# A change to a kernel

A Trainium2 kernel in raw Bass. Each change is traced through the code before it is run; then its result is given, and at the end why.

## The inputs

From the reference program:

~~~python
D_MODEL = 1024
BATCH = 1
SEQ = 512
DEPTH = 2
GRID_W = 64
CTX_LEN = 256
N_MIXERS = 2
N_FNET_LAYERS = (DEPTH + 1) // 2
N_RWKV_LAYERS = DEPTH // 2
N_VRES_LAYERS = N_RWKV_LAYERS - 1
FNET_GROUPS = 4
FNET_GROUP_DIM = D_MODEL // FNET_GROUPS
HEAD_SIZE = 64
N_HEADS = D_MODEL // HEAD_SIZE
D_DECAY_LORA = 64
D_AAA_LORA = 64
D_MV_LORA = 32
D_GATE_LORA = 128
N_DIRS = 2
N_EXPERTS = 16
D_EXPERT = 1024
CAPACITY_FACTOR = 2
NORM_EPS = 1e-6
LNX_EPS = 64e-5
HEAD_DIM = 64
N_GROUP_HEADS = 4
GROUP_WIDTH = N_GROUP_HEADS * HEAD_DIM
MIX_WIDTH = 4 * GROUP_WIDTH
MLA_Q_RANK = 256
MLA_KV_RANK = 128
MLA_NOPE = 64
MLA_ROPE = 32
MLA_V = 64
SWA_KV_HEADS = 2
SWA_WINDOW = 128
IDX_HEADS = 8
IDX_DIM = 32
DSA_TOPK = 256
FOX_HEADS = 4
D_FF = 4 * D_MODEL
ROPE_THETA = 10000.0
Q_BLOCK = 128
EPS = 1e-6
IN_WIDTH = sum(IN_SPLITS)
_drawn_inputs = setup_inputs
def setup_inputs(seed=0):
    out = dict(first_inputs(seed))
    for name, value in second_inputs(seed + 1).items():
        if name != "x":
            out[name + "_2"] = value
    return out
def setup_inputs(seed=0):
    import zlib
    import numpy as np
    out = dict(_drawn_inputs(seed))
    spreads = {}
    factors = {'ada_b': 3.033,
     'fnet_bo': 7.535,
     'rw_w1': 3.38,
     'rw_w2': 3.361,
     'rw_lnx_b': 8.0,
     'mla_q_norm_2': 8.0,
     'mla_kv_norm_2': 5.794,
     'swa_sinks_2': 8.0,
     'fox_b_f_2': 3.88}
    for name, (base, spread) in spreads.items():
        noise = np.random.default_rng([zlib.crc32(name.encode()), seed]).standard_normal(out[name].shape)
        drawn = base * np.exp(spread * noise) if base else spread * noise
        out[name] = __import__('jax').numpy.asarray(drawn.astype(out[name].dtype))
    for name, factor in factors.items():
        out[name] = (out[name] * factor).astype(out[name].dtype)
    return out
~~~

## The kernel

This version passes the check below. Parts that the changes do not touch are left out, as marked.

~~~python
import concourse.bass as bass
from concourse import mybir
from contextlib import ExitStack, contextmanager
import math
import numpy as np
D = 1024
KT = D // 128
NX, NC = 512, 256
NE = 16
CAPX, CAPC = 2 * NX // NE, 2 * NC // NE
FILL = CAPX + CAPC
HALF = 512
RING = 3
ADA_SLABS, FNET_SLABS, EXPERT_SLABS, RWKV_SLABS, LAYER_SLABS = 24, 4, 6, 10, 24
SLABS = ADA_SLABS + FNET_SLABS + 2 * NE * EXPERT_SLABS + RWKV_SLABS + 2 * LAYER_SLABS
WORK = 24 * 1024 + 256 + NX
LORA_SLAB = ADA_SLABS + FNET_SLABS + NE * EXPERT_SLABS + 7
CH, GC = 64, 4
# ... lines 19 to 41 left out
for _name, _w in [("cos64", 512), ("sin64", 512), ("cos32", 512), ("sin32", 512), ("rot64", 128), ("rot32", 128),
                  ("causal", 896), ("window", 896), ("upto", 896)]:
    TAB2[_name] = (_n, _n + _w)
# ... lines 45 to 52 stand in the diff
}
class Tally:
# ... lines 55 to 57 left out
    def at(self, more=0):
        v = self.n + more
# ... lines 60 to 65 stand in the diff
    def __init__(self, eng, K):
        self.eng, self.K = eng, K
        self.t = {k: Tally() for k in ("slab", "filled", "fed", "asked", "answered", "afilled", "masked", "weighted", "normalised")}
        self.bank, self.abank, self.width = 0, 0, 8
    def add(self, name):
        self.t[name].n += 1
        return 1
    def next(self, name):
        self.t[name].n += 1
        return self.t[name].at()
    def first_bank(self):
        self.bank = 0
        return self.t["filled"].at()
    def reuses(self):
        return self.bank >= self.width
    def reused(self):
        return self.t["filled"].at(1 - self.width)
    def next_bank(self):
        self.bank += 1
        return self.K.banks[(self.bank - 1) % self.width]
    def split_banks(self):
        self.bank, self.abank, self.width = 0, 0, 4
# ... lines 88 to 97 left out
        i, per = self.pair
# ... lines 99 to 104 left out
        for i, per in turn.loops:
# ... lines 106 to 111 left out
    def loop(self, name, turns):
        first = {k: t.n for k, t in self.t.items()}
        with self.eng.Fori(0, turns) as i:
            for k, t in self.t.items():
                t.loops.append((i, PER[name].get(k, 0)))
            yield i
            for k, t in self.t.items():
                t.loops.pop()
                got = t.n - first[k]
                if got and got != PER[name].get(k, 0):
                    self.K.wrong.add((name, k, got))
                if got:
                    t.n = first[k] + PER[name].get(k, 0) * turns
def build(nc, slabs_d, vecs_d, tabs1_d, tabs2_d, aux_d, x_d, ctx_d, out_d, spill_d):
# ... lines 126 to 130 left out
    with stack:
        def sb(name, shape):
            return stack.enter_context(nc.sbuf_tensor(name, shape, f32))
        def sem(name):
            return stack.enter_context(nc.semaphore(name))
        ring = [sb(f"ring{s}", [128, KT, HALF]) for s in range(RING)]
        resx, resc = sb("resx", [128, KT, NX]), sb("resc", [128, KT, NC])
        hx, hc = sb("hx", [128, KT, NX]), sb("hc", [128, KT, NC])
        vecs, tabs1 = sb("vecs_sb", [128, NVEC]), sb("tabs1_sb", [128, NTAB1])
        mod = sb("mod", [128, 2, 6, KT, 2])
        cell = sb("cell", [1, 1])[:, :]
        work = sb("work", [128, WORK])
# ... lines 143 to 148 stand in the diff
            wrong = set()
            banks = P
        K.ring = ring
        def vec(name):
            return vecs[:, VEC[name][0]:VEC[name][1]]
        def tab(name):
            return tabs1[:, TAB1[name][0]:TAB1[name][1]]
        def cut(whole, at, *shape):
            n = math.prod(shape)
            v = whole[:, at:at + n]
            if len(shape) == 2:
                v = v.rearrange("p (a b) -> p a b", a=shape[0])
            if len(shape) == 3:
                v = v.rearrange("p (a b c) -> p a b c", a=shape[0], b=shape[1])
            return v
        def flat(t):
            return t[:, :, :].rearrange("p a b -> p (a b)")
        ident, ones, headones = tab("ident"), tab("ones"), tab("headones")
# ... lines 167 to 181 left out
        htok = cut(work, 0, 6, D)
        o = 6 * D
        aff_wide, o = cut(work, o, 6, NE + 2), o + 6 * (NE + 2)
# ... lines 185 to 209 stand in the diff
        Vx, o = cut(work, o, KT, NX), o + KT * NX
        Kc, o = cut(work, o, KT, NC), o + KT * NC
# ... lines 212 to 218 left out
        NT, MT, QB, QK, BK, AM = ([] for _ in range(6))
# ... lines 220 to 242 left out
        T = MT
# ... lines 244 to 255 left out
        eye2 = tab("eye2")
# ... lines 257 to 322 left out
        PAIR_ACT += [(n_, d_, b_) for d_, b_, _ in UNITS for n_ in ("BK", "At")]
        PAIR_ACT += [("MV", d_, b_) for d_, b_, _ in UNITS]
        PAIR_ACT += [("T", d_, l_, b_) for l_ in range(1, 6) for d_, b_, _ in UNITS]
# ... lines 326 to 331 stand in the diff
        def _(sp):
            sp.dma_start(vecs[:, :], vecs_d).then_inc(tables_loaded, 16)
            sp.dma_start(tabs1[:, :], tabs1_d).then_inc(tables_loaded, 16)
            sp.dma_start(resx[:, :, :], x_d.rearrange("(k p) t -> p k t", p=128)).then_inc(tables_loaded, 16)
            sp.dma_start(resc[:, :, :], ctx_d.rearrange("(k p) t -> p k t", p=128)).then_inc(tables_loaded, 16)
            for s in range(RING):
                sp.dma_start(flat(ring[s]), slabs_d[s]).then_inc(slab_loaded[s], 16)
            rounds = SLABS // RING
            with sp.Fori(1, rounds) as i:
                for s in range(RING):
                    sp.wait_ge(slab_used, i * RING + (s - RING + 1))
                    sp.dma_start(flat(ring[s]), slabs_d[i * RING + s]).then_inc(slab_loaded[s], 16)
            for n in range(rounds * RING, SLABS):
                sp.wait_ge(slab_used, n - RING + 1)
                sp.dma_start(flat(ring[n % RING]), slabs_d[n]).then_inc(slab_loaded[n % RING], 16)
        @block.tensor
        def _(pe):
            me = Side(pe, K)
            t = me.t
            def mm(out, lhsT, rhs, k, n):
                return pe.matmul(out, lhsT, rhs, start=(k == 0), stop=(k == n - 1))
            def square_sums(parts):
                pe.wait_ge(fed, me.next("fed"))
                pe.wait_ge(drained, me.first_bank())
                for sq, n, w in parts:
                    if me.reuses():
                        pe.wait_ge(drained, me.reused())
# ... lines 359 to 362 left out
            def transposed(parts):
                if me.reuses():
                    pe.wait_ge(drained, me.reused())
# ... lines 366 to 424 left out
            for f in range(KT):
                g, half = f // 2, f % 2
                for seg, tiles in ((0, range(0, 4)), (1, range(4, 6))):
                    if me.reuses():
                        pe.wait_ge(drained, me.reused())
                    b = me.next_bank()
                    n = 0
                    for part in range(2):
                        for j, tt in enumerate(tiles):
                            at = g * 512 + part * 256 + half * 128
# ... lines 435 to 441 left out
            pe.drain().then_inc(slab_used, 2)
            pe.wait_ge(fed, me.next("fed"))
            pe.wait_ge(drained, me.first_bank())
            for _ in range(2):
# ... lines 446 to 452 stand in the diff
                pe.wait_ge(drained, me.first_bank())
                def htile(k, tt):
                    return hx[:, k, tt * 128:(tt + 1) * 128] if tt < 4 else hc[:, k, (tt - 4) * 128:(tt - 3) * 128]
                if me.reuses():
                    pe.wait_ge(drained, me.reused())
# ... lines 458 to 470 left out
                if me.reuses():
                    pe.wait_ge(drained, me.reused())
                b = me.next_bank()
                for tt in range(tiles):
                    m = pe.transpose(b[:, tt * NE:(tt + 1) * NE], slot[0:NE, tt * 128:(tt + 1) * 128], ident[0:NE, 0:NE])
# ... lines 476 to 560 stand in the diff
            lora = me.next_slab()
            for j, what, mt, ns in W_MIX:
                segs = [(256, NX)] if what in "rg" else [(256, NX), (0, NC)]
                for half in range(ns):
                    if what in "wag":
                        w, first = lora, 128 * "wag".index(what)
                    else:
                        pe.wait_ge(slab_loaded[me.slot()], me.landed())
                        w, first = me.next_slab(), 0
                    pe.wait_ge(drained, me.first_bank())
# ... lines 571 to 581 left out
                    if what not in "wav":
                        pe.drain().then_inc(slab_used, 1)
            pe.wait_ge(slab_loaded[me.slot()], me.landed())
# ... lines 585 to 587 left out
            two = (slice(0, 64), slice(64, 128))
            def heads2(out, lhsT, rhs, k=0, n=1):
                for r in two:
# ... lines 591 to 599 stand in the diff
                for _ in range(n):
                    mm(K.banks[me.bank % me.width][:, :], headones, HG, 0, 1)
            def head_sums(x):
                pe.wait_ge(drained, me.reused())
                mm(me.next_bank()[:, :], headones, x, 0, 1).then_inc(filled, me.add("filled"))
            with me.loop("pair", KT) as i:
                me.pair = (i, {"dve": PER["pair"]["filled"], "act": PER["pair"]["afilled"]})
                pe.wait_ge(fed, me.next("fed"))
                pe.wait_ge(drained, me.first_bank())
                me.split_banks()
                for a, n in ((0, NC), (NC, NX)):
                    mm(me.next_bank()[:, 0:n], headones, ksq[:, a:a + n], 0, 1).then_inc(filled, me.add("filled"))
                for d in range(2):
                    rows = two[d]
# ... lines 614 to 776 left out
            with me.loop("layer", 2):
# ... lines 778 to 838 left out
                    mm(b[:, :], tab2(f"rot{d}"), tile(tl, j), 0, 1).then_inc(filled, me.add("filled"))
# ... lines 840 to 862 left out
                            mm(b[:, 0:k1 - k0], tile(qt, qj)[rows, q], tile(kt_, kj)[rows, k0:k1], 0, 1).then_inc(filled, me.add("filled"))
# ... lines 864 to 897 left out
                for half in range(2):
                    banks = [me.next_bank() for _ in range(4)]
                    for kg in range(4):
# ... lines 901 to 907 left out
                        pe.drain().then_inc(slab_used, 1)
            square_sums([(sq2, KT, NX)])
        @block.scalar
        def _(act):
            me = Side(act, K)
            t = me.t
            def root(x):
                act.wait_ge(asked, me.next("asked"))
                act.activation(x, x, ACT.Sqrt)
                act.drain().then_inc(answered, me.add("answered"))
            act.wait_ge(tables_loaded, 64)
            act.wait_ge(fed, 1)
            act.activation(cs[:, :, 0:2], vec("c").rearrange("p (k j) -> p k j", j=2), ACT.Silu)
            act.drain().then_inc(answered, me.add("answered"))
# ... lines 922 to 940 stand in the diff
            act.dma_start(spill_d, rxf).then_inc(spilled, 16)
            for what, dst in (("w", HW), ("g", HG)):
                act.wait_ge(asked, me.next("asked"))
# ... lines 944 to 948 left out
                act.drain().then_inc(answered, me.add("answered"))
# ... lines 950 to 1034 left out
        def _(v):
            me = Side(v, K)
            t = me.t
            def pass_on():
                v.memset(cell, 0.0)
            def tt(out, a, b, op):
                v.tensor_tensor(out, a, b, op)
            def ts(out, a, s1, op0, s2=None, op1=None):
                if op1 is None:
                    v.tensor_scalar(out, a, s1, None, op0)
                else:
                    v.tensor_scalar(out, a, s1, s2, op0, op1)
            def stt(out, a, s, b, op0, op1):
                v.scalar_tensor_tensor(out, a, s, b, op0, op1)
            def bc(x, *shape):
                return x.to_broadcast(list(shape))
# ... lines 1051 to 1130 left out
            for f in range(KT):
                for res, h, n, j in (segx, segc):
                    v.wait_ge(filled, me.next("filled"))
                    b = me.next_bank()
                    ts(tmp[:, 0:n], b[:, 0:n], vec("fnet_bo")[:, f:f + 1], ALU.add, mod[:, 0, 2, f, j:j + 1], ALU.mult)
                    v.drain().then_inc(drained, 1)
                    tt(res[:, f, :], res[:, f, :], tmp[:, 0:n], ALU.add)
# ... lines 1138 to 1144 stand in the diff
                v.drain().then_inc(fed, me.add("fed"))
                me.first_bank()
# ... lines 1147 to 1154 left out
                v.drain().then_inc(asked, me.add("asked"))
                v.wait_ge(answered, me.next("answered"))
# ... lines 1157 to 1179 left out
                for a, n, cap, first in ((0, NX, CAPX, 0.0), (NX, NC, CAPC, float(CAPX)))[:1 + ctx]:
                    part = left[0:NE, a:a + n]
# ... lines 1182 to 1198 left out
                v.tensor_copy(stok[:, 0:tiles, 0:NE], b[:, 0:tiles * NE].rearrange("p (t e) -> p t e", e=NE))
                v.drain().then_inc(drained, 1)
                v.memset(aff_wide[:, :, NE:NE + 2], 0.0)
# ... lines 1202 to 1293 stand in the diff
            hxg = hx[:, :, :].rearrange("p k (r c) -> p k r c", c=64)
# ... lines 1295 to 1771 left out
def shape_tables():
# ... lines 1773 to 1795 left out
        half = d // 2
# ... lines 1797 to 1822 left out
    first = np.zeros((128, 4096))
# ... lines 1824 to 1826 left out
def lay_out(i):
# ... lines 1828 to 1830 left out
    slabs = np.zeros((SLABS, 128, 4096), f)
    n = 0
    def add(w):
        nonlocal n
        k, cols = w.shape
        for c in range(0, cols, 512):
            part = w[:, c:c + 512]
# ... lines 1838 to 1851 stand in the diff
    n += 2
# ... lines 1853 to 1865 left out
    cols = [np.arange(e - s, e) for s, e in zip(sizes, ends)]
    (acq, ackv, akr, bq, bk, bv, cq, ck, cv, cqi, cki, cw, dq, dk, dv, df) = cols
    swap = np.concatenate([np.arange(64 * h, 64 * h + 64) for h in (0, 2, 1, 3)])
    order = np.concatenate([acq, ackv, bq[swap], bk, cq, ck, cqi, dq, dk, np.tile(akr, 4), np.tile(cki, 4), bv, cv, dv, cw, df])
# ... lines 1870 to 1916 left out
~~~

## The check

Each version is built for the chip and then run in the instruction-level simulator with its race detector on. The run must end, and the outputs must be finite and agree with the reference within bounds. A version can fail by a data race, a semaphore race, a deadlock, NaN or inf, wrong values, a read of memory that it has not written, or a refusal by the build. The simulator fills memory that was never written with NaN and refuses most reads of bytes that still belong to an earlier tile.

## Change 1, to the kernel above

~~~diff
--- before.py
+++ after.py
@@ -45,8 +45,8 @@
     _n += _w
 NTAB2 = _n
 PER = {
-    "expert_ctx": dict(slab=12, filled=32, fed=7, asked=4, answered=4),
-    "expert": dict(slab=12, filled=24, fed=7, asked=4, answered=4),
+    "expert_ctx": dict(slab=12, fed=1),
+    "expert": dict(slab=12, fed=1),
     "pair": dict(slab=0, filled=95, fed=27, asked=4, answered=4, afilled=62, masked=36),
     "layer": dict(slab=24, filled=271, fed=10, asked=22, answered=21, afilled=64, weighted=16, normalised=16),
     "ada": dict(slab=3, filled=3, fed=0, asked=0, answered=0),
@@ -60,6 +60,37 @@
         for i, per in self.loops:
             v = i * per + v
         return v
+EX_PE = {
+    True: ["xs0", "xs1", "xsc", "putx", "putc", "g0", "u0", "g1", "T0", "u1", "T1", "d0", "d1",
+           "sx0", "sx1", "sx2", "sx3", "sc0", "sx4", "sx5", "sx6", "sx7", "sc1"],
+    False: ["xs0", "xs1", "putx", "g0", "u0", "g1", "T0", "u1", "T1", "d0", "d1"] + [f"sx{_f}" for _f in range(8)],
+}
+EX_DVE = {
+    True: ["xs0", "xs1", "xsc", "putx", "putc", "hid0", "hid1", "ys0", "ys1",
+           "sx0", "sx1", "sx2", "sx3", "sc0", "sx4", "sx5", "sx6", "sx7", "sc1"],
+    False: ["xs0", "xs1", "putx", "hid0", "hid1", "ys0", "ys1"] + [f"sx{_f}" for _f in range(8)],
+}
+EX_ACT = ["g0", "g1", "T0", "T1"]
+EX_BANK = {
+    True: {
+        "xs0": (0, "dve", "sx3", 1), "xs1": (1, "dve", "sc0", 1), "xsc": (2, "dve", "sc0", 1),
+        "putx": (3, "dve", "sc1", 1), "putc": (4, "dve", "sx5", 1),
+        "g0x": (5, "dve", "sx6", 1), "g0c": (6, "dve", "sx7", 1), "u0x": (7, "dve", "sc1", 1), "u0c": (0, "dve", "xs0", 0),
+        "g1x": (1, "dve", "xs1", 0), "g1c": (2, "dve", "xsc", 0), "T0x": (3, "dve", "putx", 0), "T0c": (4, "dve", "putc", 0),
+        "u1x": (5, "act", "g0", 0), "u1c": (6, "act", "g0", 0), "d0x": (7, "dve", "hid0", 0), "d0c": (0, "dve", "hid0", 0),
+        "T1x": (1, "act", "g1", 0), "T1c": (2, "act", "g1", 0), "d1x": (3, "act", "T0", 0), "d1c": (4, "act", "T0", 0),
+        "sx0": (5, "dve", "hid1", 0), "sx1": (6, "dve", "hid1", 0), "sx2": (7, "dve", "ys0", 0), "sx3": (0, "dve", "ys0", 0),
+        "sc0a": (1, "act", "T1", 0), "sc0b": (2, "act", "T1", 0), "sx4": (3, "dve", "ys1", 0), "sx5": (4, "dve", "ys1", 0),
+        "sx6": (5, "dve", "sx0", 0), "sx7": (6, "dve", "sx1", 0), "sc1a": (7, "dve", "sx2", 0), "sc1b": (3, "dve", "sx4", 0),
+    },
+    False: {
+        "xs0": (0, "dve", "ys0", 1), "xs1": (1, "act", "T1", 1), "putx": (2, "dve", "ys1", 1),
+        "g0x": (3, "dve", "sx5", 1), "u0x": (4, "dve", "sx6", 1), "g1x": (5, "dve", "sx7", 1), "T0x": (6, "dve", "sx3", 1),
+        "u1x": (7, "dve", "sx4", 1), "d0x": (0, "dve", "xs0", 0), "T1x": (1, "dve", "xs1", 0), "d1x": (2, "dve", "putx", 0),
+        "sx0": (3, "act", "g0", 0), "sx1": (4, "dve", "hid0", 0), "sx2": (5, "act", "g1", 0), "sx3": (6, "act", "T0", 0),
+        "sx4": (7, "dve", "hid1", 0), "sx5": (3, "dve", "sx0", 0), "sx6": (4, "dve", "sx1", 0), "sx7": (5, "dve", "sx2", 0),
+    },
+}
 def place_in(order, name):
     return order.index(name) + 1
 class Side:
@@ -143,6 +174,7 @@
         P = [stack.enter_context(nc.psum_tensor(f"bank{i}", [128, 512], f32)) for i in range(8)]
         slab_loaded = [sem(f"slab_loaded{s}") for s in range(RING)]
         filled_act, drained_act, masked, spilled, pe_steps, weighted, normalised = (sem(n) for n in ("filled_act", "drained_act", "masked", "spilled", "pe_steps", "weighted", "normalised"))
+        ex_filled, ex_drained, ex_drained_act = (sem(n) for n in ("ex_filled", "ex_drained", "ex_drained_act"))
         slab_used, filled, drained, fed, mix_used = (sem(n) for n in ("slab_used", "filled", "drained", "fed", "mix_used"))
         asked, answered, tables_loaded, aux_loaded, stored = (sem(n) for n in ("asked", "answered", "tables_loaded", "aux_loaded", "stored"))
         class K:
@@ -185,25 +217,26 @@
         stok, o = cut(work, o, 6, NE + 2), o + 6 * (NE + 2)
         aff = aff_wide[:, :, 0:NE]
         amax, o = cut(work, o, 6), o + 6
-        affe, o = cut(work, o, 2, 6), o + 12
         affT, o = cut(work, o, 768), o + 768
         left, o = cut(work, o, 768), o + 768
         slot, o = cut(work, o, 768), o + 768
         top8, o = cut(work, o, 8), o + 8
         pickx, o = cut(work, o, 4, 2 * CAPX), o + 8 * CAPX
         pickc, o = cut(work, o, 2, 2 * CAPC), o + 4 * CAPC
-        xtok, o = cut(work, o, D), o + D
-        ctok, o = cut(work, o, D // 2), o + D // 2
-        eselx, o = cut(work, o, 2 * CAPX), o + 2 * CAPX
-        eselc, o = cut(work, o, 2 * CAPC), o + 2 * CAPC
-        xsT, o = [cut(work, o + j * KT * 96, KT, 96) for j in range(2)], o + 2 * KT * 96
-        hid, o = [cut(work, o + j * KT * 96, KT, 96) for j in range(2)], o + 2 * KT * 96
-        gact, o = cut(work, o, 4, 96), o + 4 * 96
+        wpickx, o = cut(work, o, 4, 2 * CAPX), o + 8 * CAPX
+        wpickc, o = cut(work, o, 2, 2 * CAPC), o + 4 * CAPC
+        xsTx, o = cut(work, o, KT, 2 * CAPX), o + KT * 2 * CAPX
+        xsTc, o = cut(work, o, KT, 2 * CAPC), o + KT * 2 * CAPC
+        gactx, o = cut(work, o, 2, HALF), o + 2 * HALF
+        gactc, o = cut(work, o, 2, HALF // 2), o + HALF
+        hidx, o = cut(work, o, HALF), o + HALF
+        hidc, o = cut(work, o, HALF // 2), o + HALF // 2
+        hidTx, o = cut(work, o, KT, 2 * CAPX), o + KT * 2 * CAPX
+        hidTc, o = cut(work, o, KT, 2 * CAPC), o + KT * 2 * CAPC
         putx, o = cut(work, o, NX), o + NX
         putc, o = cut(work, o, NC), o + NC
-        gate, o = cut(work, o, 2), o + 2
         ysx, o = cut(work, o, D), o + D
-        ysc, o = cut(work, o, D), o + D
+        ysc, o = cut(work, o, 2, HALF // 2), o + HALF
         ones768, o = cut(work, o, 768), o + 768
         Rx, o = cut(work, 0, KT + 1, NX), (KT + 1) * NX
         Kx, o = cut(work, o, KT, NX), o + KT * NX
@@ -326,6 +359,18 @@
         PAIR_ACT += [("WU", d_, b_) for d_, b_, _ in UNITS]
         def mask_no(d, l, b):
             return 6 * l + 3 * d + b + 1
+        def ex_count(order, l, i, name, first=0):
+            per = {c: len(order[c]) if isinstance(order, dict) else len(order) for c in (True, False)}
+            names = order[l == 0] if isinstance(order, dict) else order
+            return i * per[l == 0] + (first + (NE // 2 * per[True] if l else 0) + place_in(names, name))
+        def ex_pe(l, i, name):
+            return ex_count(EX_PE, l, i, name)
+        def ex_dve(l, i, name):
+            return ex_count(EX_DVE, l, i, name, len(EX_DVE[True]))
+        def ex_act(l, i, name):
+            return ex_count(EX_ACT, l, i, name)
+        def ex_bank(l, name):
+            return P[EX_BANK[l == 0][name][0]]
         W_MIX = [(1, "w", 1, 1), (4, "a", 1, 1), (5, "g", 1, 1), (0, "r", 4, 2), (2, "k", 4, 2), (3, "v", 4, 2)]
         block = stack.enter_context(nc.Block())
         @block.sync
@@ -446,7 +491,6 @@
                 dense(None, [(hx, NX), (hc, NC)])
             def moe(l, ctx):
                 tiles = 6 if ctx else 4
-                S_ = CAPX + CAPC if ctx else CAPX
                 W = NX + NC * ctx
                 square_sums([(sqx, KT, NX)] + [(sqc, KT, NC)] * ctx)
                 pe.wait_ge(fed, me.next("fed"))
@@ -476,85 +520,111 @@
                 m.then_inc(filled, me.add("filled"))
                 pe.wait_ge(fed, me.next("fed"))
                 pe.wait_ge(drained, me.first_bank())
-                def bank():
-                    pe.wait_ge(drained, me.reused())
-                    return me.next_bank()
                 def slab():
                     pe.wait_ge(slab_loaded[me.slot()], me.landed())
                     return me.next_slab()
-                with me.loop("expert_ctx" if ctx else "expert", NE // 2):
-                    for half in range(2):
-                        b = bank()
-                        for tt in range(4):
-                            m = mm(b[:, :], pickx[:, tt, :], htok[:, tt, half * 512:(half + 1) * 512], tt, 4)
-                        m.then_inc(filled, me.add("filled"))
-                    if ctx:
-                        b = bank()
+                with me.loop("expert_ctx" if ctx else "expert", NE // 2) as i:
+                    def bank(name):
+                        b, engine, step, before = EX_BANK[ctx][name]
+                        if engine == "dve":
+                            pe.wait_ge(ex_drained, ex_dve(l, i - before, step))
+                        else:
+                            pe.wait_ge(ex_drained_act, ex_act(l, i - before, step))
+                        return P[b]
+                    def rows_x(b, stationary, w, k):
+                        for j in range(2):
+                            m = mm(b[64 * j:64 * j + 64, :], stationary[:, k, 64 * j:64 * j + 64], w[:, 4 * j + k % 4, :], k, KT)
+                        return m
+                    def rows_c(b, stationary, w, k):
                         for half in range(2):
-                            for tt in range(2):
-                                m = mm(b[half * 64:half * 64 + 64, :], pickc[:, tt, :], htok[:, 4 + tt, half * 512:(half + 1) * 512], tt, 2)
-                        m.then_inc(filled, me.add("filled"))
-                    b = bank()
-                    for j in range(2):
-                        for tt in range(4):
-                            out = b[0:CAPX, j:j + 1] if ctx else b[j * CAPX:(j + 1) * CAPX, 0:1]
-                            m = mm(out, pickx[:, tt, j * CAPX:(j + 1) * CAPX], affe[:, j, tt:tt + 1], tt, 4)
+                            for j in range(2):
+                                s = 64 * half + 32 * j
+                                m = mm(b[s:s + 32, 0:256], stationary[:, k, 32 * j:32 * j + 32], w[:, 4 * j + k % 4, 256 * half:256 * half + 256], k, KT)
+                        return m
+                    def first_half(bx, bcx, sx, sc):
+                        w = slab()
+                        for k in range(4):
+                            m = rows_x(bx, sx, w, k)
                         if ctx:
-                            for tt in range(2):
-                                m = mm(b[CAPX:S_, j:j + 1], pickc[:, tt, j * CAPC:(j + 1) * CAPC], affe[:, j, 4 + tt:5 + tt], tt, 2)
-                    if ctx:
-                        m = mm(b[0:2 * CAPC, NC:2 * NC], eselc[0:NE, :], slot[0:NE, NX:W], 0, 1)
-                    m.then_inc(filled, me.add("filled"))
-                    mm(bank()[:, 0:NX], eselx[0:NE, :], slot[0:NE, 0:NX], 0, 1).then_inc(filled, me.add("filled"))
-                    pe.wait_ge(fed, me.next("fed"))
-                    for half in range(2):
-                        b = bank()
+                            for k in range(4):
+                                m = rows_c(bcx, sc, w, k)
+                        m.then_inc(slab_used, 1)
+                    def second_half(bx, bcx, sx, sc):
+                        w = slab()
+                        if ctx:
+                            for k in range(4, 8):
+                                rows_c(bcx, sc, w, k)
+                        for k in range(4, 8):
+                            m = rows_x(bx, sx, w, k)
+                        m.then_inc(ex_filled, 1)
+                    def turned(h):
+                        bx = bank(f"T{h}x")
                         for q in range(4):
-                            m = pe.transpose(b[:, q * 128:(q + 1) * 128], xtok[:, half * 512 + q * 128:half * 512 + (q + 1) * 128], ident)
-                        m.then_inc(filled, me.add("filled"))
-                    if ctx:
-                        b = bank()
-                        pe.sem_inc(pe_steps)
-                        for f in range(KT):
-                            if f == 4:
-                                pe.drain()
-                            rows = slice(f // 4 * 64, f // 4 * 64 + 64)
-                            m = pe.transpose(b[:, f * 64:(f + 1) * 64], ctok[rows, f % 4 * 128:(f % 4 + 1) * 128], ident[rows, rows])
-                        m.then_inc(filled, me.add("filled"))
-                    pe.wait_ge(fed, me.next("fed"))
-                    for j in range(2):
-                        for _ in range(4):
-                            w = slab()
-                            b = bank()
-                            for m4 in range(4):
-                                for k in range(KT):
-                                    m = mm(b[:, m4 * FILL:(m4 + 1) * FILL], w[:, k, m4 * 128:(m4 + 1) * 128], xsT[j][:, k, :], k, KT)
-                            m.then_inc(filled, me.add("filled"))
-                            pe.drain().then_inc(slab_used, 1)
+                            m = mm(bx[:, q * 128:(q + 1) * 128], hidx[:, q * 128:(q + 1) * 128], ident, 0, 1)
+                        if ctx:
+                            bcx = bank(f"T{h}c")
+                            for q in range(2):
+                                m = mm(bcx[:, q * 128:(q + 1) * 128], hidc[:, q * 128:(q + 1) * 128], ident, 0, 1)
+                        m.then_inc(ex_filled, 1)
+                    pe.wait_ge(fed, me.t["fed"].at())
                     me.add("fed")
                     for half in range(2):
-                        for j in range(2):
-                            if half == 0:
-                                pe.wait_ge(fed, me.next("fed"))
-                            w = slab()
-                            if ctx or j == 0:
-                                b = bank()
-                            rows = slice(0, S_) if ctx else slice(j * CAPX, (j + 1) * CAPX)
-                            for k in range(KT):
-                                m = mm(b[rows, :], hid[j][:, k, 0:S_], w[:, k, :], k, KT)
-                            if ctx or j:
-                                m.then_inc(filled, me.add("filled"))
-                            pe.drain().then_inc(slab_used, 1)
+                        b = bank(f"xs{half}")
+                        for q in range(4):
+                            f = 4 * half + q
+                            for tt in range(4):
+                                m = mm(b[:, q * 128:(q + 1) * 128], htok[:, tt, f * 128:(f + 1) * 128], pickx[:, tt, :], tt, 4)
+                        m.then_inc(ex_filled, 1)
+                    if ctx:
+                        b = bank("xsc")
+                        for f in range(KT):
+                            for tt in range(2):
+                                m = mm(b[:, f * 64:(f + 1) * 64], htok[:, 4 + tt, f * 128:(f + 1) * 128], pickc[:, tt, :], tt, 2)
+                        m.then_inc(ex_filled, 1)
+                    b = bank("putx")
+                    for tt in range(4):
+                        m = mm(b[:, tt * 128:(tt + 1) * 128], wpickx[:, tt, :], ident, 0, 1)
+                    m.then_inc(ex_filled, 1)
+                    if ctx:
+                        b = bank("putc")
+                        for tt in range(2):
+                            for half in range(2):
+                                m = mm(b[64 * half:64 * half + 64, tt * 128:(tt + 1) * 128], wpickc[:, tt, :], ident, 0, 1)
+                        m.then_inc(ex_filled, 1)
+                    pe.wait_ge(ex_drained, ex_dve(l, i, "xsc" if ctx else "xs1"))
+                    for h in range(2):
+                        for what in "gu":
+                            if (what, h) == ("u", 1):
+                                pe.wait_ge(ex_drained, ex_dve(l, i, "hid0"))
+                                turned(0)
+                            bx = bank(f"{what}{h}x")
+                            bcx = bank(f"{what}{h}c") if ctx else None
+                            first_half(bx, bcx, xsTx, xsTc)
+                            second_half(bx, bcx, xsTx, xsTc)
+                    d0x, d0c = bank("d0x"), bank("d0c") if ctx else None
+                    pe.wait_ge(ex_drained_act, ex_act(l, i, "T0"))
+                    first_half(d0x, d0c, hidTx, hidTc)
+                    pe.wait_ge(ex_drained, ex_dve(l, i, "hid1"))
+                    turned(1)
+                    d1x, d1c = bank("d1x"), bank("d1c") if ctx else None
+                    first_half(d1x, d1c, hidTx, hidTc)
+                    pe.wait_ge(ex_drained_act, ex_act(l, i, "T1"))
+                    second_half(d0x, d0c, hidTx, hidTc)
+                    second_half(d1x, d1c, hidTx, hidTc)
+                    pe.wait_ge(ex_drained, ex_dve(l, i, "putc" if ctx else "putx"))
                     for half in range(2):
-                        pe.wait_ge(fed, me.next("fed"))
+                        pe.wait_ge(ex_drained, ex_dve(l, i, f"ys{half}"))
                         for f in range(4 * half, 4 * half + 4):
-                            mm(bank()[:, :], ysx[:, f * 128:(f + 1) * 128], putx, 0, 1).then_inc(filled, me.add("filled"))
-                            if ctx and f % 2:
-                                b = bank()
-                                for q in range(2):
-                                    m = mm(b[:, q * NC:(q + 1) * NC], ysc[0:2 * CAPC, (f - 1 + q) * 128:(f + q) * 128], putc[0:2 * CAPC, :], 0, 1)
-                                m.then_inc(filled, me.add("filled"))
-                pe.wait_ge(drained, me.first_bank())
+                            mm(bank(f"sx{f}")[:, :], ysx[:, f * 128:(f + 1) * 128], putx, 0, 1).then_inc(ex_filled, 1)
+                        if ctx:
+                            ba, bb = bank(f"sc{half}a"), bank(f"sc{half}b")
+                            for c in range(2):
+                                for q, b in ((0, ba), (1, bb)):
+                                    rows = slice(64 * q, 64 * q + 64)
+                                    m = mm(b[:, c * NC:(c + 1) * NC], ysc[rows, half, c * 128:(c + 1) * 128], putc[rows, :], 0, 1)
+                            m.then_inc(ex_filled, 1)
+                pe.wait_ge(ex_drained, ex_dve(l, NE // 2 - 1, "sc1" if ctx else "sx7"))
+                me.first_bank()
             moe(0, True)
             square_sums([(sqx, KT, NX), (sqc, KT, NC)])
             pe.wait_ge(slab_loaded[me.slot()], me.landed())
@@ -591,9 +661,7 @@
                     m = pe.matmul(out[r], lhsT[r], rhs[r], start=(k == 0), stop=(k == n - 1))
                 return m
             def turn2(out, in_):
-                lower, upper = two
-                pe.transpose(out[lower], in_[lower], eye2[lower])
-                return pe.matmul(out[upper], in_[upper], eye2[upper], start=True, stop=True)
+                return heads2(out, in_, eye2)
             def keep_warm(n):
                 if me.reuses():
                     pe.wait_ge(drained, me.reused())
@@ -922,19 +990,31 @@
             root(rstd)
             def moe(l, ctx):
                 tiles = 6 if ctx else 4
-                S_ = CAPX + CAPC if ctx else CAPX
                 root(rstd[:, 0:NX + NC * ctx])
                 act.wait_ge(asked, me.next("asked"))
                 act.activation(aff[:, 0:tiles, :], aff[:, 0:tiles, :], ACT.Exp)
                 act.drain().then_inc(answered, me.add("answered"))
-                me.first_bank()
-                with me.loop("expert_ctx" if ctx else "expert", NE // 2):
-                    me.bank += 8 if ctx else 6
-                    for _ in range(4):
-                        b, _ = me.next_bank(), me.next_bank()
-                        act.wait_ge(asked, me.next("asked"))
-                        act.activation(gact[:, :, 0:S_], b[:, 0:4 * FILL].rearrange("p (a b) -> p a b", a=4)[:, :, 0:S_], ACT.Silu)
-                        act.drain().then_inc(answered, me.add("answered"))
+                with me.loop("expert_ctx" if ctx else "expert", NE // 2) as i:
+                    def silu(h):
+                        bx = ex_bank(l, f"g{h}x")
+                        act.wait_ge(ex_filled, ex_pe(l, i, f"g{h}"))
+                        if ctx:
+                            act.activation(gactc[:, h, :], ex_bank(l, f"g{h}c")[:, 0:256], ACT.Silu).then_inc(slab_used, 1)
+                            act.activation(gactx[:, h, :], bx[:, :], ACT.Silu).then_inc(ex_drained_act, 1)
+                        else:
+                            act.activation(gactx[:, h, 0:256], bx[:, 0:256], ACT.Silu).then_inc(slab_used, 1)
+                            act.activation(gactx[:, h, 256:512], bx[:, 256:512], ACT.Silu).then_inc(ex_drained_act, 1)
+                    def turned(h):
+                        act.wait_ge(ex_filled, ex_pe(l, i, f"T{h}"))
+                        if ctx:
+                            act.activation(hidTc[:, 4 * h:4 * h + 4, :].rearrange("p (a c) n -> p c a n", a=2),
+                                           ex_bank(l, f"T{h}c")[:, 0:256].rearrange("p (c a n) -> p c a n", c=2, a=2), ACT.Copy)
+                        act.activation(hidTx[:, 4 * h:4 * h + 4, :], ex_bank(l, f"T{h}x")[:, :].rearrange("p (q n) -> p q n", q=4),
+                                       ACT.Copy).then_inc(ex_drained_act, 1)
+                    silu(0)
+                    silu(1)
+                    turned(0)
+                    turned(1)
             moe(0, True)
             root(rstd)
             act.wait_ge(asked, me.next("asked"))
@@ -1138,7 +1218,6 @@
                     v.drain()
             def moe(l, ctx):
                 tiles = 6 if ctx else 4
-                S_ = CAPX + CAPC if ctx else CAPX
                 W = NX + NC * ctx
                 segs = [segx, segc] if ctx else [segx]
                 norm(segs, [sqx, sqc], rstd, modulated(l, 1))
@@ -1202,92 +1281,69 @@
                 v.memset(stok[:, :, NE:NE + 2], -1.0)
                 v.drain()
                 def picks(first):
-                    for j in range(2):
-                        tt(pickx[:, :, j * CAPX:(j + 1) * CAPX], bc(tab("iota_row")[:, 0:CAPX].unsqueeze(1), 128, 4, CAPX),
-                           bc(stok[:, 0:4, bass.ds(first + j, 1)], 128, 4, CAPX), ALU.is_equal)
-                        if ctx:
-                            tt(pickc[:, :, j * CAPC:(j + 1) * CAPC], bc(tab("iota_row")[:, CAPX:CAPX + CAPC].unsqueeze(1), 128, 2, CAPC),
-                               bc(stok[:, 4:6, bass.ds(first + j, 1)], 128, 2, CAPC), ALU.is_equal)
-                            v.tensor_copy(eselc[0:NE, j * CAPC:(j + 1) * CAPC], bc(ident[0:NE, bass.ds(first + j, 1)], NE, CAPC))
-                        v.tensor_copy(eselx[0:NE, j * CAPX:(j + 1) * CAPX], bc(ident[0:NE, bass.ds(first + j, 1)], NE, CAPX))
-                        v.tensor_copy(affe[:, j, 0:tiles].unsqueeze(2), aff_wide[:, 0:tiles, bass.ds(first + j, 1)])
+                    e2 = bass.ds(first, 2)
+                    v.tensor_tensor(pickx.rearrange("p t (j s) -> p t j s", j=2), bc(tab("iota_row")[:, 0:CAPX].unsqueeze(1).unsqueeze(1), 128, 4, 2, CAPX),
+                                    bc(stok[:, 0:4, e2].unsqueeze(3), 128, 4, 2, CAPX), ALU.is_equal)
+                    if ctx:
+                        v.tensor_tensor(pickc.rearrange("p t (j s) -> p t j s", j=2), bc(tab("iota_row")[:, CAPX:CAPX + CAPC].unsqueeze(1).unsqueeze(1), 128, 2, 2, CAPC),
+                                        bc(stok[:, 4:6, e2].unsqueeze(3), 128, 2, 2, CAPC), ALU.is_equal)
+                    v.drain()
+                    if ctx:
+                        v.tensor_tensor(wpickc.rearrange("p t (j s) -> p t j s", j=2), pickc.rearrange("p t (j s) -> p t j s", j=2),
+                                        bc(aff_wide[:, 4:6, e2].unsqueeze(3), 128, 2, 2, CAPC), ALU.mult)
+                    return v.tensor_tensor(wpickx.rearrange("p t (j s) -> p t j s", j=2), pickx.rearrange("p t (j s) -> p t j s", j=2),
+                                           bc(aff_wide[:, 0:4, e2].unsqueeze(3), 128, 4, 2, CAPX), ALU.mult)
+                if ctx:
+                    picks(0).then_inc(ex_drained, len(EX_DVE[True]))
                     v.drain().then_inc(fed, me.add("fed"))
-                if not ctx:
-                    for j in range(2):
-                        v.memset(xsT[j][:, :, CAPX:FILL], 0.0)
-                picks(0)
-                me.first_bank()
+                else:
+                    picks(0).then_inc(fed, me.add("fed"))
                 with me.loop("expert_ctx" if ctx else "expert", NE // 2) as e:
                     for half in range(2):
-                        v.wait_ge(filled, me.next("filled"))
-                        v.tensor_copy(xtok[:, half * 512:(half + 1) * 512], me.next_bank()[:, :])
-                        v.drain().then_inc(drained, 1)
+                        v.wait_ge(ex_filled, ex_pe(l, e, f"xs{half}"))
+                        v.tensor_copy(xsTx[:, 4 * half:4 * half + 4, :], ex_bank(l, f"xs{half}")[:, :].rearrange("p (q n) -> p q n", q=4)).then_inc(ex_drained, 1)
                     if ctx:
-                        v.wait_ge(filled, me.next("filled"))
-                        v.tensor_copy(ctok, me.next_bank()[:, :])
-                        v.drain().then_inc(drained, 1)
-                    v.drain().then_inc(fed, me.add("fed"))
-                    v.wait_ge(filled, me.next("filled"))
-                    b = me.next_bank()
+                        v.wait_ge(ex_filled, ex_pe(l, e, "xsc"))
+                        v.tensor_copy(xsTc, ex_bank(l, "xsc")[:, :].rearrange("p (f n) -> p f n", f=KT)).then_inc(ex_drained, 1)
+                    v.wait_ge(ex_filled, ex_pe(l, e, "putx"))
+                    v.tensor_copy(putx, ex_bank(l, "putx")[:, :]).then_inc(ex_drained, 1)
                     if ctx:
-                        v.tensor_copy(gate[0:S_, :], b[0:S_, 0:2])
-                        ts(putc[0:2 * CAPC, :], b[0:2 * CAPC, NC:2 * NC], tab("iota_col")[0:2 * CAPC, 1:2], ALU.is_equal)
-                    else:
-                        v.tensor_copy(gate[:, 0:1], b[:, 0:1])
-                    v.drain().then_inc(drained, 1)
-                    v.wait_ge(filled, me.next("filled"))
-                    ts(putx, me.next_bank()[:, 0:NX], tab("iota_col")[:, 0:1], ALU.is_equal)
-                    v.drain().then_inc(drained, 1)
+                        v.wait_ge(ex_filled, ex_pe(l, e, "putc"))
+                        v.tensor_copy(putc, ex_bank(l, "putc")[:, 0:NC]).then_inc(ex_drained, 1)
+                    picks(e * 2 + 2).then_inc(fed, me.add("fed"))
+                    for h in range(2):
+                        v.wait_ge(ex_filled, ex_pe(l, e, f"u{h}"))
+                        v.wait_ge(ex_drained_act, ex_act(l, e, f"g{h}"))
+                        bx = ex_bank(l, f"u{h}x")
+                        if ctx:
+                            v.tensor_tensor(hidc, gactc[:, h, :], ex_bank(l, f"u{h}c")[:, 0:256], ALU.mult).then_inc(slab_used, 1)
+                            v.tensor_tensor(hidx, gactx[:, h, :], bx[:, :], ALU.mult).then_inc(ex_drained, 1)
+                        else:
+                            v.tensor_tensor(hidx[:, 0:256], gactx[:, h, 0:256], bx[:, 0:256], ALU.mult).then_inc(slab_used, 1)
+                            v.tensor_tensor(hidx[:, 256:512], gactx[:, h, 256:512], bx[:, 256:512], ALU.mult).then_inc(ex_drained, 1)
                     for half in range(2):
-                        v.wait_ge(filled, me.next("filled"))
-                        b = me.next_bank()[:, :].rearrange("p (f s) -> p f s", f=4)
-                        for j in range(2):
-                            v.tensor_copy(xsT[j][:, 4 * half:4 * half + 4, 0:CAPX], b[:, :, j * CAPX:(j + 1) * CAPX])
-                        v.drain().then_inc(drained, 1)
-                    if ctx:
-                        v.wait_ge(filled, me.next("filled"))
-                        b = me.next_bank()[:, :].rearrange("p (f s) -> p f s", f=KT)
-                        for j in range(2):
-                            v.tensor_copy(xsT[j][:, :, CAPX:S_], b[:, :, j * CAPC:(j + 1) * CAPC])
-                        v.drain().then_inc(drained, 1)
-                    v.drain().then_inc(fed, me.add("fed"))
-                    picks(e * 2 + 2)
-                    for j in range(2):
-                        for half in range(2):
-                            v.wait_ge(filled, me.next("filled"))
-                            me.next_bank()
-                            v.wait_ge(filled, me.next("filled"))
-                            bu = me.next_bank()
-                            pass_on()
-                            v.drain().then_inc(asked, me.add("asked"))
-                            v.wait_ge(answered, me.next("answered"))
-                            tt(hid[j][:, 4 * half:4 * half + 4, 0:S_], gact[:, :, 0:S_], bu[:, 0:4 * FILL].rearrange("p (a b) -> p a b", a=4)[:, :, 0:S_], ALU.mult)
-                            v.drain().then_inc(drained, 2)
-                        v.drain().then_inc(fed, me.add("fed"))
+                        v.wait_ge(ex_filled, ex_pe(l, e, f"d{half}"))
+                        bx, at = ex_bank(l, f"d{half}x"), 512 * half
+                        if ctx:
+                            v.tensor_copy(ysc[:, half, :], ex_bank(l, f"d{half}c")[:, 0:256]).then_inc(slab_used, 1)
+                            v.tensor_copy(ysx[:, at:at + 512], bx[:, :]).then_inc(ex_drained, 1)
+                        else:
+                            v.tensor_copy(ysx[:, at:at + 256], bx[:, 0:256]).then_inc(slab_used, 1)
+                            v.tensor_copy(ysx[:, at + 256:at + 512], bx[:, 256:512]).then_inc(ex_drained, 1)
                     for half in range(2):
-                        cols = slice(half * 512, (half + 1) * 512)
-                        if not ctx:
-                            v.wait_ge(filled, me.next("filled"))
-                            ts(ysx[:, cols], me.next_bank()[:, :], gate[:, 0:1], ALU.mult)
-                            v.drain().then_inc(drained, 1)
-                        for j in range(2 * ctx):
-                            v.wait_ge(filled, me.next("filled"))
-                            b = me.next_bank()
-                            ts(ysx[j * CAPX:(j + 1) * CAPX, cols], b[0:CAPX, :], gate[0:CAPX, j:j + 1], ALU.mult)
-                            ts(ysc[j * CAPC:(j + 1) * CAPC, cols], b[CAPX:S_, :], gate[CAPX:S_, j:j + 1], ALU.mult)
-                            v.drain().then_inc(drained, 1)
-                        v.drain().then_inc(fed, me.add("fed"))
-                    for f in range(KT):
-                        v.wait_ge(filled, me.next("filled"))
-                        b = me.next_bank()
-                        stt(resx[:, f, :], b[:, :], mod[:, l, 5, f, 0:1], resx[:, f, :], ALU.mult, ALU.add)
-                        v.drain().then_inc(drained, 1)
-                        if ctx and f % 2:
-                            v.wait_ge(filled, me.next("filled"))
-                            b = me.next_bank()
+                        for f in range(4 * half, 4 * half + 4):
+                            v.wait_ge(ex_filled, ex_pe(l, e, f"sx{f}"))
+                            v.scalar_tensor_tensor(resx[:, f, :], ex_bank(l, f"sx{f}")[:, :], mod[:, l, 5, f, 0:1], resx[:, f, :], ALU.mult, ALU.add).then_inc(ex_drained, 1)
+                        if ctx:
+                            v.wait_ge(ex_filled, ex_pe(l, e, f"sc{half}"))
                             for q in range(2):
-                                stt(resc[:, f - 1 + q, :], b[:, q * NC:(q + 1) * NC], mod[:, l, 5, f - 1 + q, 1:2], resc[:, f - 1 + q, :], ALU.mult, ALU.add)
-                            v.drain().then_inc(drained, 1)
+                                b = ex_bank(l, f"sc{half}{'ab'[q]}")
+                                for c in range(2):
+                                    f = 4 * half + 2 * q + c
+                                    m = v.scalar_tensor_tensor(resc[:, f, :], b[:, c * NC:(c + 1) * NC], mod[:, l, 5, f, 1:2], resc[:, f, :], ALU.mult, ALU.add)
+                            m.then_inc(ex_drained, 1)
+                me.first_bank()
+                v.drain()
             moe(0, True)
             norm([segx, segc], [sqx, sqc], rstd, modulated(1, 0))
             v.drain()
@@ -1838,14 +1894,22 @@
             slabs[n].reshape(128, 8, 512)[:, 0:k // 128, 0:part.shape[1]] = part.reshape(k // 128, 128, -1).transpose(1, 0, 2)
             n += 1
     def moe(l):
+        nonlocal n
         for e in range(0, NE, 2):
-            for j in range(2):
-                for h in range(2):
-                    add(g["moe_wg"][l, e + j][:, 512 * h:512 * h + 512])
-                    add(g["moe_wu"][l, e + j][:, 512 * h:512 * h + 512])
+            def halves(w, h):
+                nonlocal n
+                for kk in range(2):
+                    for j in range(2):
+                        part = g[w][l, e + j][512 * kk:512 * kk + 512, 512 * h:512 * h + 512]
+                        slabs[n].reshape(128, 8, 512)[:, 4 * j:4 * j + 4, :] = part.reshape(4, 128, 512).transpose(1, 0, 2)
+                    n += 1
             for h in range(2):
-                for j in range(2):
-                    add(g["moe_wd"][l, e + j][:, 512 * h:512 * h + 512])
+                halves("moe_wg", h)
+                halves("moe_wu", h)
+            first = n
+            halves("moe_wd", 0)
+            halves("moe_wd", 1)
+            slabs[[first + 1, first + 2]] = slabs[[first + 2, first + 1]]
     for l in range(2):
         add(g["ada_w"][l])
     slabs[n], slabs[n + 1] = fnet1, fnet2
~~~

### Trace

1. Hunks in order.
- `PER`: both expert loops become `slab=12, fed=1`. New tables `EX_PE`, `EX_DVE`, `EX_ACT`, `EX_BANK` cover banks 0-7.
- New semaphores `ex_filled`, `ex_drained`, `ex_drained_act`.
- `work` layout: adds `wpickx/c`, `xsTx/c`, `gactx/c`, `hidx/c`, `hidTx/c`; `ysc` becomes `(2, 256)`; the gate buffers go.
- Count helpers `ex_pe`, `ex_dve`, `ex_act`.
- PE `moe` rewritten; `turn2` becomes `heads2(out, in_, eye2)`.
- ACT and DVE `moe` rewritten, with `slab_used` now also raised there.
- `lay_out`: each expert slab holds half of the K rows for two experts; the two middle `moe_wd` slabs are swapped.

2. Space. Up to `top8`: 6144+108+108+6+2304+8 = 8678. Picks add 1280 (9958), `xsT*` 1536 (11494), `gact*` 1536 (13030), `hid*` 768 (13798), `hidT*` 1536 (15334), `put*` 768 (16102), `ys*` 1536 (17638), `ones768` 768: 18406 of 25344 words. It fits.

3. Counts. DVE makes 5+2+2+10 = 19 increments of `ex_drained` per ctx trip, in `EX_DVE` order, and 15 otherwise. PE makes 23 and 19. At l=0, i=0, a `before=1` wait has value -19+19+place, at most 19, and `picks(0).then_inc(ex_drained, len(EX_DVE[True]))` supplies 19. Trip 4's `xs0` waits for 3*19+19+13 = 89, which is `sx3` of trip 3. Layer 1 starts from 19+152 = 171; its i=0 waits are 156+place, at most 171. For `xs1`, `ex_act(1,-1,"T1")` = -4+32+4 = 32, the total of layer 0. All counts agree.

4. `fed`. Before the loop both sides are at N. Trip i waits N+i, and DVE's `picks(e * 2 + 2).then_inc(fed, me.add("fed"))` brings N+e+1. Last trip: `ds(16, 2)` of 18 columns, set by the two memsets. Closed.

5. Banks, ctx. Bank 3: `putx`, `T0x` (DVE putx), `d1x` (ACT T0), `sx4` (ys1), `sc1b` (sx4), next `putx` (sc1). Bank 0: `xs0`, `u0c`, `d0c` (hid0), `sx3` (ys0), next `xs0` (sx3). Bank 5: `g0x`, `u1x` (ACT g0), `sx0` (hid1), `sx6`, next `g0x` (sx6). Banks 1, 2, 4, 6, 7 chain likewise. Non-ctx bank 3: `g0x`, `sx0` (ACT g0), `sx5` (sx0), next `g0x` (sx5). Each named step is the last reader. The final `sc1`/`sx7` wait frees them all.

6. PSUM groups. `rows_x` keeps expert 0 on rows 0-63 and expert 1 on 64-127; `rows_c` uses one 32-row quadrant per group, so one `start` does not clear another's bits. The Trainium skill gives the zero region as bank times written quadrants and allows start partitions 0/32/64/96. The two row tiles of `sc` go to different banks `ba` and `bb`.

7. Values. `T0c` has columns (c, a, n) with feature 512h+256a+128c; ACT stores it at chunk 4h+2a+c, which the rearrange `(a c)` gives. `resc` uses f = 4*half+2q+c, matching rows 64q of `ysc`. `putx` is the transpose of `wpickx`, so the affinity is folded in. Slab order d0a, d1a, d0b, d1b after the swap equals PE's order. Values close.

8. Buffer reuse. `picks` in a trip overwrites `pickx/c` and `wpickx/c`; DVE has waited for `xs1`, `xsc`, `putx`, `putc`. `hidx` for h=1 waits on `u1`, issued after `T0`. `hidTx` is rewritten at the next `T0`, after `d1`. `putx`, `putc`, `ysx` are rewritten after `sx7`/`sc1`. DVE's own `pickx` to `wpickx` dependence has `v.drain()`. `resx[7]` is carried through the `g1x` wait on `sx7`, or the `putx` wait on `sc1` in ctx. Closed.

9. Deadlock. `u1` needs `hid0`, which needs `u0` and ACT `g0`, both earlier. d1b's load needs the uses through d0a; d0b's needs u1b, raised by DVE at `hid1`, which depends on no `d`. Closed.

10. `slab_used`: who raises it? PE: `m.then_inc(slab_used, 1)` in `first_half`. ACT: `act.activation(gactc[:, h, :], ...).then_inc(slab_used, 1)`. DVE: `v.tensor_tensor(hidc, ...).then_inc(slab_used, 1)` and the `ysc` copy. The consumer is `sp.wait_ge(slab_used, i * RING + (s - RING + 1))`, a step of one per slab. Six PE, two ACT and four DVE make 12 per trip, so the total is right.

11. Are those increments ordered? Let a trip begin at count S. g0a: PE, S+1. g0b: ACT after `ex_filled` g0. u0a: PE, after its `u0` banks and slab; its banks are `u0x` (sc1 of the last trip) and `u0c` (`xs0`), so nothing makes PE wait for ACT `g0`. u0a's slab was allowed to load by the previous trip's uses. So SP's wait for S+2 can be met by ACT's g0b increment or by PE's u0a increment. SP's waits do not order those two.

12. Does the overtaking overwrite data? A PE increment for u0a follows g0b's matmuls on PE, and the Trainium skill states that MATMULs complete in program order. Any increment for slab s comes after PE read every earlier slab. So the count never lets a load overwrite an unread slab; wrong bytes are not the failure. The remaining fault is the ambiguity: S+2 is an intermediate value reachable by different increments on two engines. It recurs with DVE's u0b against PE's g1a: `g1x` waits only for `xs1`, not `hid0`.

13. Other operands. The `picks` operands have three free dimensions with a zero step; DVE takes one PSUM input at most, and no GpSimd touches PSUM. `turn2` uses the matmul form already used for its upper half, in separate quadrants. No refusal shows.

14. Weighing. Counts, banks, values and buffer lives close. The one open place is `slab_used`, raised by PE, ACT and DVE with no order between some neighbouring increments while SP waits at each unit step. It is harmless to the data, but it is a wait that different increments can meet, from the first expert trip on. A semaphore race is the likelier outcome; a pass is possible if the detector follows only the ordering of data.

Verdict before the run: it fails with a semaphore race (chance of passing: 42 in 100).

### Result

The version failed with a semaphore race.

~~~text
SemaphoreRace: PE (I-1006) increments semaphore 113:slab_used from 30 to 31 and is not ordered after SP (I-12818)'s wait for it >= 30, which can be met by Activation (I-7020) (incremented it to 30) and also by this update: on hardware the wait may pass after either.
~~~

## Trying a fix

Steps 10, 11 and 14 found it: SP's wait for slab_used >= 30 counts Activation's increment to 30, the g0b one, while PE's increment to 31, the u0a one, is ordered after neither. One engine, PE, has to raise both halves; the DVE increments have the same slip.

~~~diff
--- before.py
+++ after.py
@@ -558,4 +558,5 @@
                             m = rows_x(bx, sx, w, k)
                         m.then_inc(ex_filled, 1)
+                        pe.drain().then_inc(slab_used, 1)
                     def turned(h):
                         bx = bank(f"T{h}x")
@@ -1000,9 +1001,6 @@
                         act.wait_ge(ex_filled, ex_pe(l, i, f"g{h}"))
                         if ctx:
-                            act.activation(gactc[:, h, :], ex_bank(l, f"g{h}c")[:, 0:256], ACT.Silu).then_inc(slab_used, 1)
-                            act.activation(gactx[:, h, :], bx[:, :], ACT.Silu).then_inc(ex_drained_act, 1)
-                        else:
-                            act.activation(gactx[:, h, 0:256], bx[:, 0:256], ACT.Silu).then_inc(slab_used, 1)
-                            act.activation(gactx[:, h, 256:512], bx[:, 256:512], ACT.Silu).then_inc(ex_drained_act, 1)
+                            act.activation(gactc[:, h, :], ex_bank(l, f"g{h}c")[:, 0:256], ACT.Silu)
+                        act.activation(gactx[:, h, :], bx[:, :], ACT.Silu).then_inc(ex_drained_act, 1)
                     def turned(h):
                         act.wait_ge(ex_filled, ex_pe(l, i, f"T{h}"))
@@ -1317,18 +1315,12 @@
                         bx = ex_bank(l, f"u{h}x")
                         if ctx:
-                            v.tensor_tensor(hidc, gactc[:, h, :], ex_bank(l, f"u{h}c")[:, 0:256], ALU.mult).then_inc(slab_used, 1)
-                            v.tensor_tensor(hidx, gactx[:, h, :], bx[:, :], ALU.mult).then_inc(ex_drained, 1)
-                        else:
-                            v.tensor_tensor(hidx[:, 0:256], gactx[:, h, 0:256], bx[:, 0:256], ALU.mult).then_inc(slab_used, 1)
-                            v.tensor_tensor(hidx[:, 256:512], gactx[:, h, 256:512], bx[:, 256:512], ALU.mult).then_inc(ex_drained, 1)
+                            v.tensor_tensor(hidc, gactc[:, h, :], ex_bank(l, f"u{h}c")[:, 0:256], ALU.mult)
+                        v.tensor_tensor(hidx, gactx[:, h, :], bx[:, :], ALU.mult).then_inc(ex_drained, 1)
                     for half in range(2):
                         v.wait_ge(ex_filled, ex_pe(l, e, f"d{half}"))
                         bx, at = ex_bank(l, f"d{half}x"), 512 * half
                         if ctx:
-                            v.tensor_copy(ysc[:, half, :], ex_bank(l, f"d{half}c")[:, 0:256]).then_inc(slab_used, 1)
-                            v.tensor_copy(ysx[:, at:at + 512], bx[:, :]).then_inc(ex_drained, 1)
-                        else:
-                            v.tensor_copy(ysx[:, at:at + 256], bx[:, 0:256]).then_inc(slab_used, 1)
-                            v.tensor_copy(ysx[:, at + 256:at + 512], bx[:, 256:512]).then_inc(ex_drained, 1)
+                            v.tensor_copy(ysc[:, half, :], ex_bank(l, f"d{half}c")[:, 0:256])
+                        v.tensor_copy(ysx[:, at:at + 512], bx[:, :]).then_inc(ex_drained, 1)
                     for half in range(2):
                         for f in range(4 * half, 4 * half + 4):
~~~

Each trip keeps twelve slab_used increments, six at the end of first_half and six on the new drains, all from PE in slab order, so each uncounted increment follows the counted ones. ex_drained still gets 19 or 15 per trip and ex_drained_act four. No wait is added that could close a cycle. The remaining risk is a second fault in the rewritten expert loops, in banks, buffer reuse or values, that the early stop hid. Chance of passing: 73 in 100.

The patched version passed the check.

The pass confirms the cause and the new order as a whole; the version was not run on a chip, and no hunk was tested alone. The patch cures the race by putting all twelve increments on PE. "has to raise both halves" is too strong: waits on PE could also order them. "the DVE increments have the same slip" holds at `hid0` and `hid1`, not at the `ys` copies, which PE waits for before the next trip. Crediting the second-half slabs without `pe.drain()` is given up; `first_half` still credits its slab from its last matmul.

## Why change 1 failed

An increment that a wait for at least a count did not count is safe when it is ordered after that wait, or after the increments that the wait counted. The message itself objects on the first ground, and nothing in the failing version supplies the second. Before the change the expert loops raised `slab_used` on PE alone, by `pe.drain().then_inc(slab_used, 1)`, so each later increment followed the counted ones in PE's own order.

A chip would likely lose no data. Every increment follows PE's reading of its slab, ACT and DVE waiting on `ex_filled` first. The Trainium skill has matmuls complete in program order, so a count of k implies that the first k slabs were read.

The trace in hindsight. Step 11 decided it. Its S is 24 + 4 = 28 at the first expert trip. The result settles step 14's doubt, which was a guess about the detector: it objects to the unordered increment although the loads stay safe, as step 12 argued. The u0b against g1a pair of step 12 was not reported by a run; the patched version removes it too, because DVE no longer raises `slab_used` in the expert loops. Recounts of steps 2, 3 and 10 hold: 18406 of 25344 words, 3*19+19+13 = 89, 171 and 32 at the layer change, and 6+2+4 = 12 increments per trip, which the patched version keeps as 6+6 on PE.

To carry over. When a change lets several engines raise a semaphore that another queue waits on for at least a count, check for each wait that every increment that it did not count is ordered after it, or after the increments that it counted; a correct total and safe data do not satisfy the check.
